# A change to a kernel

A Trainium2 kernel in Tile. Each change is traced through the code before it is run; then its result is given, and at the end why.

## The inputs

From the reference program:

~~~python
D_MODEL = 2048
BATCH = 1
SEQ = 256
DEPTH = 1
D_HEAD = 128
NSA_HEADS = 8
NSA_KV_GROUPS = 2
NSA_Q_PER_KV = NSA_HEADS // NSA_KV_GROUPS
SB_HEADS = 8
MIX_WIDTH = (NSA_HEADS + SB_HEADS) * D_HEAD
NSA_KV_WIDTH = NSA_KV_GROUPS * D_HEAD
IN_WIDTHS = (NSA_HEADS * D_HEAD,) + (NSA_KV_WIDTH,) * 6 + (NSA_HEADS * 3,) + (SB_HEADS * D_HEAD,) * 3
IN_COLS = sum(IN_WIDTHS)
CMP_LEN = 32
CMP_STRIDE = 16
SEL_LEN = 64
SEL_TOPK = 16
WINDOW = 512
Q_BLOCK = 128
T5_BUCKETS = 32
T5_MAX_DIST = 128
N_MEM = 256
MEM_HEADS = 4
MEM_HEAD_DIM = 128
PEER_N_KEYS = 128
PEER_N_EXPERTS = PEER_N_KEYS * PEER_N_KEYS
PEER_HEADS = 8
PEER_TOPK = 16
PEER_D_KEY = 256
PEER_TOK_BLOCK = 128
RMS_EPS = 1e-6
NEG_INF = -1e30
BIG = 1e9
kernel_name = 'hybrid_nsa_stickbreak_peer'
_drawn_inputs = setup_inputs
def setup_inputs(seed: int = 0) -> dict:
    key = jax.random.key(seed)
    ks = jax.random.split(key, 24)
    def nrm(k, shape, scale):
        return jax.random.normal(k, shape, jnp.float32) * scale
    def gain(k, shape):
        return 1.0 + 0.02 * jax.random.normal(k, shape, jnp.float32)
    L = DEPTH
    return {
        'x': nrm(ks[0], (BATCH, SEQ, D_MODEL), 1.0),
        'mem': nrm(ks[1], (BATCH, N_MEM, D_MODEL), 1.0),
        't5_table': nrm(ks[2], (T5_BUCKETS, NSA_HEADS), 0.2),
        'norm_mix': gain(ks[3], (L, D_MODEL)),
        'w_in': nrm(ks[4], (L, D_MODEL, IN_COLS), D_MODEL ** -0.5),
        'cmp_pos_k': nrm(ks[5], (L, CMP_LEN, D_HEAD), 0.02),
        'cmp_w1_k': nrm(ks[6], (L, CMP_LEN * D_HEAD, D_HEAD), (CMP_LEN * D_HEAD) ** -0.5),
        'cmp_w2_k': nrm(ks[7], (L, D_HEAD, D_HEAD), D_HEAD ** -0.5),
        'cmp_pos_v': nrm(ks[8], (L, CMP_LEN, D_HEAD), 0.02),
        'cmp_w1_v': nrm(ks[9], (L, CMP_LEN * D_HEAD, D_HEAD), (CMP_LEN * D_HEAD) ** -0.5),
        'cmp_w2_v': nrm(ks[10], (L, D_HEAD, D_HEAD), D_HEAD ** -0.5),
        'w_out': nrm(ks[11], (L, MIX_WIDTH, D_MODEL), MIX_WIDTH ** -0.5),
        'norm_mem_q': gain(ks[12], (L, D_MODEL)),
        'norm_mem_kv': gain(ks[13], (L, D_MODEL)),
        'w_mem_q': nrm(ks[14], (L, D_MODEL, MEM_HEADS * MEM_HEAD_DIM), D_MODEL ** -0.5),
        'w_mem_k': nrm(ks[15], (L, D_MODEL, MEM_HEADS * MEM_HEAD_DIM), D_MODEL ** -0.5),
        'w_mem_v': nrm(ks[16], (L, D_MODEL, MEM_HEADS * MEM_HEAD_DIM), D_MODEL ** -0.5),
        'w_mem_o': nrm(ks[17], (L, MEM_HEADS * MEM_HEAD_DIM, D_MODEL), (MEM_HEADS * MEM_HEAD_DIM) ** -0.5),
        'norm_ffn': gain(ks[18], (L, D_MODEL)),
        'peer_w_q': nrm(ks[19], (L, D_MODEL, PEER_HEADS * PEER_D_KEY), D_MODEL ** -0.5),
        'peer_sub_keys': nrm(ks[20], (L, PEER_HEADS, 2, PEER_N_KEYS, PEER_D_KEY // 2), (PEER_D_KEY // 2) ** -0.5),
        'peer_u': nrm(ks[21], (L, PEER_N_EXPERTS, D_MODEL), D_MODEL ** -0.5),
        'peer_v': nrm(ks[22], (L, PEER_N_EXPERTS, D_MODEL), (PEER_HEADS * PEER_TOPK) ** -0.5),
        'norm_final': gain(ks[23], (D_MODEL,)),
    }
def setup_inputs(seed=0):
    import zlib
    import numpy as np
    out = dict(_drawn_inputs(seed))
    spreads = {}
    factors = {'norm_mix': 5.058,
     'cmp_pos_k': 8.0,
     'cmp_pos_v': 8.0,
     'norm_mem_q': 8.0,
     'norm_mem_kv': 8.0,
     'norm_ffn': 54.727,
     'norm_final': 8.292}
    for name, (base, spread) in spreads.items():
        noise = np.random.default_rng([zlib.crc32(name.encode()), seed]).standard_normal(out[name].shape)
        drawn = base * np.exp(spread * noise) if base else spread * noise
        out[name] = __import__('jax').numpy.asarray(drawn.astype(out[name].dtype))
    for name, factor in factors.items():
        out[name] = (out[name] * factor).astype(out[name].dtype)
    return out
~~~

## The kernel

This version passes the check below. Parts that the changes do not touch are left out, as marked.

~~~python
import math
from contextlib import ExitStack
import numpy as np
import concourse.bass as bass
import concourse.tile as tile
from concourse import mybir
# ... lines 7 to 12 stand in the diff
AX = mybir.AxisListType
T = 256
D = 2048
KD = D // 128
DH = 128
SCALE = DH ** -0.5
EPS = 1e-6
NEG = -1e30
N_CMP = 15
HALF = 1024
RAW, HI, LO = 4, 3, 3
# ... lines 24 to 33 stand in the diff
    def __init__(self, tc, a):
        self.tc, self.nc, self.a = tc, tc.nc, a
        self.written = ([], [])
        self.spread = {}
    def raw(self, src):
        t = self.st.tile([128, 4 * W], F32, tag="raw", name="raw", bufs=RAW)[:, :HALF]
        self.nc.sync.dma_start(t, src)
        return t
    def split(self, src, eng=None):
        return self.parts(self.raw(src), eng)
    def parts(self, raw, eng=None):
        nc = self.nc
        hi = self.st.tile([128, HALF], F32R, tag="hi", name="hi", bufs=HI)
# ... lines 47 to 52 stand in the diff
        for n, k in enumerate(ks):
            mm(ps, hi[:, n * m:(n + 1) * m], pair[:, k, :], start=first and n == 0, stop=False)
        for n, k in enumerate(ks):
            mm(ps[:, T:], lo[:, n * m:(n + 1) * m], pair[:, k, :T], start=False,
               stop=last and n == len(ks) - 1)
    def fm_short(self, ps, hi, lo, pair, ks, off):
        mm = self.nc.tensor.matmul
        for n, k in enumerate(ks):
            w = hi[:, off + n * 128:off + (n + 1) * 128]
            mm(ps, w, pair[:, k, :T], start=n == 0, stop=False)
            mm(ps, w, pair[:, k, T:], start=False, stop=False)
        for n, k in enumerate(ks):
            mm(ps, lo[:, off + n * 128:off + (n + 1) * 128], pair[:, k, :T], start=False,
               stop=n == len(ks) - 1)
    def fm_block(self, tiles, pair, engs=(None, None)):
        ps = self.acc([128, 2 * T])
        for hf in range(2):
            hi, lo = self.split(tiles[hf], engs[hf])
            self.fm_mm(ps, hi, lo, pair, range(hf * 8, hf * 8 + 8), hf == 0, hf == 1)
        return ps
    def join(self, ps, out):
        nc = self.nc
        nc.scalar.activation(out, ps[:, T:], AF.Copy)
# ... lines 76 to 78 left out
    def tm_block(self, tiles, pair, hook=None):
        mm = self.nc.tensor.matmul
        ps = [self.acc([128, 512]) for _ in range(2)]
        for q in range(8):
            if hook:
                hook(q)
            hi, lo = self.split(tiles[q])
            for n in range(2):
                k = 2 * q + n
                for tb in range(2):
                    xh = pair[:, k, tb * 128:(tb + 1) * 128]
                    xl = pair[:, k, T + tb * 128:T + (tb + 1) * 128]
                    mm(ps[tb], xh, hi[:, n * 512:(n + 1) * 512], start=k == 0, stop=False)
                    mm(ps[tb], xl, hi[:, n * 512:(n + 1) * 512], start=False, stop=False)
            for n in range(2):
                k = 2 * q + n
                for tb in range(2):
                    xh = pair[:, k, tb * 128:(tb + 1) * 128]
                    mm(ps[tb], xh, lo[:, n * 512:(n + 1) * 512], start=False, stop=k == KD - 1)
        return ps
    def make_pair(self, pair, k, src, g):
        nc = self.nc
        nc.scalar.activation(pair[:, k, :T], src, AF.Copy, scale=g)
        nc.vector.scalar_tensor_tensor(pair[:, k, T:], src, g, pair[:, k, :T].bitcast(F32),
                                       op0=ALU.mult, op1=ALU.subtract)
    def rsqrt(self, v, y, tmp):
# ... lines 105 to 109 left out
        nc.vector.tensor_scalar(tmp, tmp, -0.5, 1.5, op0=ALU.mult, op1=ALU.add)
        nc.vector.tensor_mul(y, y, tmp)
    def rstd_rows(self, ssq, out, tag="sm", bufs=1):
# ... lines 113 to 116 left out
        nc.vector.tensor_scalar(v, ps, 1.0 / D, EPS, op0=ALU.mult, op1=ALU.add)
        self.rsqrt(v, out, t)
    def square_sum(self, src, ssq, first, pool):
        nc = self.nc
        sq = pool.tile([128, 4, T], F32, tag="v_sb", name="sq")
        nc.scalar.activation(sq, src, AF.Square)
        nc.gpsimd.tensor_add(sq[:, :2, :], sq[:, :2, :], sq[:, 2:, :])
        if first:
# ... lines 125 to 128 left out
    def run(self):
        nc, tc, a = self.nc, self.tc, self.a
        with ExitStack() as top:
            enter = top.enter_context
            self.accs = ExitStack()
            self.accp = self.accs.enter_context(tc.tile_pool(name="accp", bufs=3, space=bass.MemoryType.PSUM))
            self.cst = enter(tc.tile_pool(name="cst", bufs=1))
            self.dram = enter(tc.tile_pool(name="dram", bufs=1, space=bass.MemoryType.DRAM))
            self.st = enter(tc.tile_pool(name="st", bufs=1))
# ... lines 138 to 151 stand in the diff
                         for part, (n, (lo, hi)) in enumerate(zip(ROWS, PARTS))]
            self.table = self.dram.tile([128 * 128 * T, 1], F32, name="table")
            self.by_key = self.table.rearrange("(j x) o -> j (x o)", j=128)
            self.front()
            self.peer()
    def front(self):
        nc, tc, a = self.nc, self.tc, self.a
        with ExitStack() as es:
            fp = es.enter_context(tc.tile_pool(name="fp", bufs=1))
# ... lines 161 to 169 left out
            def mem_pair(q):
                if q > 1 and q % 2 == 0:
                    self.square_sum(memT[:, 2 * q - 4:2 * q, :], ssq, q == 2, fp)
                if q % 2 == 0:
                    cs = slice(2 * q, 2 * q + 4)
# ... lines 175 to 183 left out
            for tb in range(2):
                nc.scalar.activation(vm[:, tb, :], p[tb], AF.Copy)
# ... lines 186 to 225 left out
            for tb in range(2):
                nc.scalar.activation(vt[:, tb, :], p[tb], AF.Copy, scale=rstd_t[:, tb:tb + 1])
# ... lines 228 to 237 left out
            for part in range(2):
                for r in range(0, ROWS[part], 7 * 128):
                    n = min(7, (ROWS[part] - r) // 128)
                    todo.append((self.rows[part][r:r + n * 128, :].rearrange("(p n) w -> p (n w)", n=n), n * W))
            def clear(after):
                if todo:
                    dst, n = todo.pop(0)
                    ins = nc.gpsimd.dma_start(dst, zero[:, :n])
                    tc.add_manual_dep(ins.ins, after.ins.name, SYNC, reason="not before there is room")
            for cb in range(2):
                p = self.tm_block([a["w_vsb"][cb, q] for q in range(8)], xp)
                for tb in range(2):
                    nc.scalar.activation(v_sb[:, tb, cb * 512:(cb + 1) * 512], p[tb], AF.Copy,
                                         scale=rstd_t[:, tb:tb + 1])
# ... lines 252 to 255 left out
            for h in range(8):
                qk = []
                for n in range(2):
# ... lines 259 to 262 left out
                    qk.append(t)
                after = self.stick(h, qk[0], qk[1], v_sb, sbm, tri, op)
                for _ in range(2):
                    clear(after)
# ... lines 267 to 271 left out
            for b in range(KD):
                p = self.fm_block(a["w_out"][b], op)
                t = fp.tile([128, T], F32, tag="half", name="half", bufs=2)
                nc.scalar.activation(t, p[:, T:], AF.Copy)
                nc.vector.tensor_add(hT[:, b, :], hT[:, b, :], p[:, :T])
                after = nc.vector.tensor_add(hT[:, b, :], hT[:, b, :], t)
                clear(after)
# ... lines 279 to 283 left out
            scale = fp.tile([128, 2], F32, name="scale_q")
            self.rstd_columns(ssq, scale)
            nc.vector.tensor_scalar_mul(scale, scale, SCALE)
            neg = fp.tile([128, 2], F32, name="scale_n")
            nc.vector.tensor_scalar_mul(neg, scale, -1.0)
            om = fp.tile([128, 4, 2 * T], F32R, tag="om", name="pair_om")
            qms = []
            for h in range(4):
# ... lines 292 to 294 left out
                self.mem_head(h, qm, scale, neg, kmT, vm, om)
            ssq = self.rstd
            self.x3 = self.pb.tile([128, KD, 2 * T], F32R, tag="pairb", name="pair_f")
            for b2 in range(8):
                hi, lo = self.split(a["w_mem_o"][b2], nc.gpsimd if b2 % 2 else None)
                for n in range(2):
                    b = 2 * b2 + n
                    p = self.acc([128, T])
                    self.fm_short(p, hi, lo, om, range(4), n * 512)
# ... lines 304 to 309 left out
    def rstd_columns(self, ssq, out, tag="sm", bufs=1):
        nc = self.nc
        p = self.ps.tile([128, 2], F32, tag=tag, name="ps_col", bufs=bufs)
        for tb in range(2):
# ... lines 314 to 316 left out
        nc.vector.tensor_scalar(v, p, 1.0 / D, EPS, op0=ALU.mult, op1=ALU.add)
        self.rsqrt(v, out, t)
    def bias_table(self):
# ... lines 320 to 322 left out
        hot = fp.tile([32, 512], F32, tag="l", name="hot", bufs=2)
        nc.gpsimd.dma_start(hot, a["bucket"])
# ... lines 325 to 327 left out
        nc.tensor.matmul(p, tab, hot, start=True, stop=True)
# ... lines 329 to 333 left out
        for tb in range(2):
            src = bass.AP(tensor=dr.tensor, offset=dr.offset + 128 - tb * 128, ap=[[1, 128], [512, 8], [1, T]])
            nc.gpsimd.dma_start(rev[:, tb], src)
# ... lines 337 to 341 left out
        def turned():
            for tb in range(2):
                for h in range(0, 8, 2):
                    p = self.ps.tile([128, 2, T], F32, tag="lg", name="ps_turn", bufs=2)
                    nc.tensor.matmul(p, turn, rev[:, tb, h:h + 2, :], start=True, stop=True)
                    nc.scalar.activation(self.bias[:, tb, h:h + 2, :], p, AF.Copy)
# ... lines 348 to 355 left out
    def compress(self, kT, which, consts):
# ... lines 357 to 359 left out
        for m in range(2):
            for g in range(2):
                src = kT[:, g, m * 16:m * 16 + 240].rearrange("p (c q) -> p q c", q=16)
# ... lines 363 to 390 left out
    def gates(self, xp):
        nc, a, fp = self.nc, self.a, self.fp
        src = fp.tile([128, KD * 24], F32, tag="l", name="wg", bufs=2)
        nc.sync.dma_start(src, a["w_gate"])
        hi = self.st.tile([128, HALF], F32R, tag="hi", name="wgh", bufs=HI)[:, :KD * 24]
        nc.scalar.activation(hi, src, AF.Copy)
        lo = self.st.tile([128, HALF], F32R, tag="lo", name="wgl", bufs=LO)[:, :KD * 24]
        nc.vector.tensor_tensor(out=lo, in0=src, in1=hi.bitcast(F32), op=ALU.subtract)
        p = self.acc([24, 2 * T])
        self.fm_mm(p, hi, lo, xp, range(KD), True, True, m=24)
# ... lines 401 to 405 left out
        for tb in range(2):
# ... lines 407 to 410 left out
    def softmax_rows(self, l, n, s, gate, e):
        nc, fp = self.nc, self.fp
        m = fp.tile([128, 4], F32, tag="m", name="m", bufs=3)
        nc.vector.tensor_reduce(out=m[:, :n], in_=l, axis=AX.X, op=ALU.max, negate=True)
# ... lines 415 to 424 left out
    def nsa(self, g, tb, qT, kv, vt, gates, op):
        nc, fp, ps = self.nc, self.fp, self.ps
        s = (tb + 1) * 128
        tq = slice(tb * 128, (tb + 1) * 128)
# ... lines 429 to 431 left out
        for n, name in enumerate(("k_slc", "k_win")):
            l = fp.tile([128, 4, T], F32, tag="l", name="l", bufs=2)
            for r2 in range(2):
                pl = ps.tile([128, 2, T], F32, tag="lg", name="ps_l", bufs=2)
                for r in range(2):
                    nc.tensor.matmul(pl[:, r, :s], qT[:, g * 4 + r2 * 2 + r, tq], kv[name][:, g, :s],
                                     start=True, stop=True)
                nc.vector.scalar_tensor_tensor(l[:, r2 * 2:r2 * 2 + 2, :s], pl[:, :, :s], self.qscale[:, tb:tb + 1],
                                               self.bias[:, tb, g * 4 + r2 * 2:g * 4 + r2 * 2 + 2, :s],
                                               op0=ALU.mult, op1=ALU.add)
            e = fp.tile([128, 4, T], F32, tag="p", name="e", bufs=2)
            self.softmax_rows(l[:, :, :s], 4, s, gt[:, g * 4:g * 4 + 4, n + 1], e)
            for sb in range(tb + 1):
# ... lines 445 to 449 left out
                nc.scalar.activation(eT, pt, AF.Copy)
# ... lines 451 to 454 left out
        for r in range(4):
            nc.tensor.matmul(pl[:, r, :N_CMP], qT[:, g * 4 + r, tq], self.kc[:, g * N_CMP:(g + 1) * N_CMP],
                             start=True, stop=True)
        l = fp.tile([128, 4, 16], F32, tag="lc", name="lc")
        nc.vector.scalar_tensor_tensor(l[:, :, :N_CMP], pl[:, :, :N_CMP], self.qscale[:, tb:tb + 1],
                                       self.bias[:, tb, g * 4:g * 4 + 4, 31::16], op0=ALU.mult, op1=ALU.add)
# ... lines 461 to 471 left out
        nc.scalar.activation(eT[:N_CMP], pt[:N_CMP], AF.Copy)
        nc.tensor.matmul(po, self.vc[:, g, :], eT[:N_CMP], start=False, stop=True)
        po4 = po.rearrange("p (h t) -> p h t", h=4)
        self.out_pair(op, slice(g * 4, g * 4 + 4), tq, po4)
    def out_pair(self, op, hs, tq, src):
        nc = self.nc
        hi = op[:, hs, tq]
        nc.scalar.activation(hi, src, AF.Copy)
        return nc.vector.tensor_tensor(out=op[:, hs, T + tq.start:T + tq.stop], in0=src, in1=hi.bitcast(F32),
                                       op=ALU.subtract)
    def stick(self, h, q, k, v_sb, sbm, tri, op):
# ... lines 483 to 488 left out
        nc.vector.scalar_tensor_tensor(z, pz[:, :384], SCALE, sbm, op0=ALU.mult, op1=ALU.add)
        u = w("z2")
        nc.scalar.activation(u, z, AF.Abs)
        nc.scalar.activation(u, u, AF.Exp, scale=-1.0)
        nc.scalar.activation(u, u, AF.Ln, bias=1.0)
        sp = u
        nc.vector.scalar_tensor_tensor(sp, z, 0.0, u, op0=ALU.max, op1=ALU.add)
# ... lines 496 to 504 left out
        return self.out_pair(op, 8 + h, slice(0, T), po[:, :256])
    def mem_head(self, h, qm, scale, neg, kmT, vm, om):
        nc, fp, ps = self.nc, self.fp, self.ps
        pl = ps.tile([128, 2, T], F32, tag="lg", name="ps_ml", bufs=2)
        for tb in range(2):
            nc.tensor.matmul(pl[:, tb, :], qm[:, tb * 128:(tb + 1) * 128], kmT[:, h, :], start=True, stop=True)
        m = fp.tile([128, 2], F32, tag="mm", name="mm", bufs=2)
        nc.vector.tensor_reduce(out=m, in_=pl, axis=AX.X, op=ALU.max)
# ... lines 513 to 515 left out
        for tb in range(2):
            nc.scalar.activation(e[:, tb, :], pl[:, tb, :], AF.Exp, bias=m[:, tb:tb + 1], scale=scale[:, tb:tb + 1],
                                 accum_out=z[:, tb:tb + 1])
        nc.vector.reciprocal(z, z)
        for tb in range(2):
# ... lines 521 to 527 left out
        nc.scalar.activation(eT, pt, AF.Copy)
# ... lines 529 to 532 left out
        self.out_pair(om, h, slice(0, T), po[:, :256])
    def peer(self):
        nc, tc, a = self.nc, self.tc, self.a
        with ExitStack() as es:
            self.ba = ba = es.enter_context(tc.tile_pool(name="ba", bufs=1, reuse_waits="tile"))
            self.gw = es.enter_context(tc.tile_pool(name="gw", bufs=1, reuse_waits="tile"))
            self.buf = []
# ... lines 540 to 548 left out
            def some(n):
                for _ in range(n):
                    if puts:
                        puts.pop(0)()
            with ExitStack() as e2:
                ps = self.ps = e2.enter_context(tc.tile_pool(name="ups", bufs=2, reuse_waits="tile", space=bass.MemoryType.PSUM))
                pieces = []
                with tc.tile_pool(name="tk", bufs=1, reuse_waits="tile") as tk:
# ... lines 557 to 563 left out
                    i16 = self.i16 = self.iota[:, :16]
                    for h in range(8):
# ... lines 566 to 568 left out
                        for p2 in range(2):
# ... lines 570 to 572 left out
                            pq.append(q)
                            if pieces:
                                pieces.pop(0)()
# ... lines 576 to 579 left out
                    while pieces:
                        self.u_chunk(c, False)
                        c += 1
                        pieces.pop(0)()
                        some(4)
                    assert c <= 8 * GROUP, c
                self.bb = bb = es.enter_context(tc.tile_pool(name="bb", bufs=1, reuse_waits="tile"))
                for b in range(8):
                    self.hidden_tile(bb)
# ... lines 589 to 595 stand in the diff
                first = (end + 18 + GROUP - 1) // GROUP * GROUP
                early = list(range(0, first, 4))
                done = {}
                part = 0
                late = []
                while c < 128:
                    if c % GROUP == 3 and c + 5 >= first and c + 5 < 128:
                        self.table_read(self.buf[(c + 5) // GROUP][:, :, :T], c + 5)
                    if c >= end + 14 and early:
                        g = early.pop(0)
                        t = self.st.tile([128, 4 * W], F32, tag="raw", name="gates", bufs=RAW)
                        t = t[:, :4 * T].rearrange("p (i t) -> p i t", t=T)
                        self.table_read(t, g)
                        done.setdefault(c + 1, []).append((g, t))
                    self.u_chunk(c, c >= first)
# ... lines 611 to 620 stand in the diff
                        part = 1
                    if part == 1 and not late and not self.sets:
                        for k in range(11):
                            self.fetch(k)
                    for _ in range(4):
                        if late:
                            late.pop(0)()
                assert part == 1 and self.sets and not late and not puts
            self.accs.close()
            self.v_phase()
    def hidden_tile(self, pool):
        t = pool.tile([128, GROUP, W], F32, tag="hb", name="hb", bufs=8)
        g = len(self.buf)
        self.nc.sync.dma_start(t[:, :, T:].bitcast(U32), self.a["number"][:, g * GROUP:(g + 1) * GROUP, :])
        self.buf.append(t)
    def table_read(self, dst, i):
        n = dst.shape[1]
        ins = self.nc.gpsimd.dma_start(dst, self.by_key[:, i * T:(i + n) * T].rearrange("j (i t) -> j i t", t=T))
        for old in self.spread.values():
            for w in old:
                self.tc.add_manual_dep(ins.ins, w.ins.name, SYNC, reason="gates of the table")
    def u_chunk(self, i, gated, engs=(None, None)):
        nc, a = self.nc, self.a
        p = self.fm_block(a["U"][i], self.x3, engs)
        dst = self.buf[i // GROUP][:, i % GROUP, :T]
        t = self.gw.tile([128, T], F32, tag="a", name="ut", bufs=2) if gated else dst
        self.join(p, t)
        nc.vector.tensor_mul(t, t, self.rstd)
# ... lines 649 to 668 stand in the diff
        return p
    def lists(self, part, pool, tag, bufs):
        nc, tc, cl = self.nc, self.tc, self.cl
        lo, hi = PARTS[part]
# ... lines 673 to 705 stand in the diff
                out=self.rows[part], out_offset=bass.IndirectOffsetOnAxis(ap=where[:, i - lo:i - lo + 1], axis=0),
                in_=self.buf[i // GROUP][:, i % GROUP, :], in_offset=None,
                bounds_check=ROWS[part] + n * 128 - 1, oob_is_err=False)
            tc.declare_no_dep(ins.ins, group="rows%d" % part, reason="rows of their own")
            tc.add_to_no_dep_group("rows%d" % part, ins.ins)
            self.written[part].append(ins)
            return ins
        return [(lambda i=i: write(i)) for i in range(lo, hi)]
    def topk_pieces(self, h, tb, pq, sk):
        nc, tk = self.nc, self.tk
        st = {}
        w = lambda shape, tag, dt=F32, bufs=2: tk.tile(shape, dt, tag=tag, name=tag, bufs=bufs)
        def best16(src, n, val, idx):
            nc.vector.max(out=val[:, 0:8], in_=src)
            nc.vector.max_index(out=idx[:, 0:8], in_max=val[:, 0:8], in_values=src)
            rest = w([128, 256], "rest")
            nc.vector.match_replace(out=rest[:, :n], in_to_replace=val[:, 0:8], in_values=src, imm_value=-3.0e38)
            nc.vector.max(out=val[:, 8:16], in_=rest[:, :n])
            nc.vector.max_index(out=idx[:, 8:16], in_max=val[:, 8:16], in_values=rest[:, :n])
        def keys():
# ... lines 726 to 728 left out
            st["s"] = w([128, 2, 128], "s")
            nc.scalar.activation(st["s"], p, AF.Copy, scale=self.rstd_c[:, tb:tb + 1])
            st["v"] = w([128, 2, 16], "v")
            st["i"] = w([128, 2, 16], "i", U32)
            for n in range(2):
                best16(st["s"][:, n, :], 128, st["v"][:, n, :], st["i"][:, n, :])
        def pairs():
            v = st["v"]
            cand = w([128, 16, 16], "cand")
            nc.vector.tensor_tensor(out=cand, in0=v[:, 0, :].unsqueeze(2).to_broadcast([128, 16, 16]),
                                    in1=v[:, 1, :].unsqueeze(1).to_broadcast([128, 16, 16]), op=ALU.add)
            st["bs"] = w([128, 16], "bs")
            st["bi"] = w([128, 16], "bi", U32)
            best16(cand.rearrange("p a b -> p (a b)"), 256, st["bs"], st["bi"])
        def gate():
            bs = st["bs"]
# ... lines 745 to 751 left out
            st["f"] = f = w([128, 2, 16], "if")
            nc.vector.tensor_copy(f, st["i"])
            ab = w([128, 2, 16], "ab", U32)
            nc.vector.tensor_scalar(ab[:, 0, :], st["bi"], 4, None, op0=ALU.logical_shift_right)
            nc.vector.tensor_scalar(ab[:, 1, :], st["bi"], 15, None, op0=ALU.bitwise_and)
            st["abf"] = w([128, 2, 16], "abf")
            nc.vector.tensor_copy(st["abf"], ab)
        def ids():
            key = w([128, 2, 16], "key")
            for n in range(2):
                eq = w([128, 16, 16], "eq")
                nc.vector.tensor_tensor(out=eq, in0=st["abf"][:, n, :].unsqueeze(2).to_broadcast([128, 16, 16]),
                                        in1=self.i16.unsqueeze(1).to_broadcast([128, 16, 16]), op=ALU.is_equal)
                nc.vector.tensor_tensor(out=eq, in0=eq, in1=st["f"][:, n, :].unsqueeze(1).to_broadcast([128, 16, 16]),
                                        op=ALU.mult)
                nc.vector.tensor_reduce(out=key[:, n], in_=eq, axis=AX.X, op=ALU.add)
            nc.vector.scalar_tensor_tensor(key[:, 0], key[:, 1], 128.0, key[:, 0], op0=ALU.mult, op1=ALU.add)
            hs = slice(h * 16, (h + 1) * 16)
            nc.vector.tensor_scalar(self.spot[tb][:, hs], key[:, 0], float(T), self.token[:, tb:tb + 1],
                                    op0=ALU.mult, op1=ALU.add)
            nc.vector.tensor_copy(self.place[tb][:, hs], self.spot[tb][:, hs])
        def sums():
            hs = slice(h * 16, (h + 1) * 16)
# ... lines 775 to 777 left out
            else:
                d = w([128, 16 * 112], "dup", bufs=1)[:, :16 * n].rearrange("p (a b) -> p a b", b=n)
                nc.vector.tensor_tensor(out=d, in0=self.spot[tb][:, hs].unsqueeze(2).to_broadcast([128, 16, n]),
                                        in1=self.spot[tb][:, :n].unsqueeze(1).to_broadcast([128, 16, n]),
                                        op=ALU.is_equal)
                nc.vector.tensor_tensor(out=d, in0=d, in1=self.gate[tb][:, :n].unsqueeze(1).to_broadcast([128, 16, n]),
                                        op=ALU.mult)
                t = w([128, 16], "dsum")
                nc.vector.tensor_reduce(out=t, in_=d, axis=AX.X, op=ALU.add)
                nc.vector.tensor_add(self.total[tb][:, hs], t, self.gate[tb][:, hs])
            self.puts.extend((lambda s=s: self.put_gate(h, tb, s)) for s in range(h * 16, (h + 1) * 16))
        def first():
# ... lines 790 to 796 left out
        return [first, second, third]
    def put_gate(self, h, tb, s):
        tc = self.tc
        ins = self.nc.gpsimd.indirect_dma_start(
            out=self.table, out_offset=bass.IndirectOffsetOnAxis(ap=self.place[tb][:, s:s + 1], axis=0),
            in_=self.total[tb][:, s:s + 1], in_offset=None, bounds_check=128 * 128 * T - 1, oob_is_err=False)
        tc.declare_no_dep(ins.ins, group="gates", reason="places of their own, or ordered by hand")
        tc.add_to_no_dep_group("gates", ins.ins)
        for w in self.spread.get((h - 1, tb), []):
            tc.add_manual_dep(ins.ins, w.ins.name, SYNC, reason="the same place")
        self.spread.setdefault((h, tb), []).append(ins)
# ... lines 808 to 817 stand in the diff
            self.seq += [x[1:] for x in sorted(todo)]
            self.ends.append(len(self.seq))
    def after(self, ins, part):
        assert len(self.written[part]) == PARTS[part][1] - PARTS[part][0]
        for w in self.written[part]:
# ... lines 823 to 829 stand in the diff
        if (part, cls) not in self.index:
            t = self.cl.tile([128, CAPS[part][cls]], U32, name="index%d%d" % (part, cls))
            ins = nc.gpsimd.dma_start(t.unsqueeze(2), self.listed(part, cls)[:, :, T:T + 1].bitcast(U32))
            self.after(ins, part)
            self.index[part, cls] = t
        raw = self.homes[i].tile([128, GROUP * W], F32, tag="hb", name="vrows", bufs=8)[:, :D]
        nc.gpsimd.indirect_dma_start(
            out=raw, out_offset=None, in_=self.a["V"],
            in_offset=bass.IndirectOffsetOnAxis(ap=self.index[part, cls][:, k:k + 1], axis=0),
            bounds_check=16383, oob_is_err=False)
        self.sets[i] = raw
    def v_phase(self):
        nc, tc, a = self.nc, self.tc, self.a
        fin = self.pb.tile([128, 4, D], F32, tag="pairb", name="fin")
        res = fin[:, 0:2, :].rearrange("p a d -> p (a d)").rearrange("p (k t) -> p k t", k=KD)
        gain = fin[:, 2, :]
        vw = self.gw
        mm = nc.tensor.matmul
        with ExitStack() as es:
# ... lines 849 to 855 stand in the diff
            def products(tb, hf, h, vh, vl, last=False):
                hh, hl = h
                first = not started[tb]
                for q in range(2):
                    mm(out[tb][hf * 2 + q], hh, vh[:, q * 512:(q + 1) * 512], start=first, stop=False)
                for q in range(2):
                    mm(out[tb][hf * 2 + q], hl, vh[:, q * 512:(q + 1) * 512], start=False, stop=False)
                for q in range(2):
                    ins = mm(out[tb][hf * 2 + q], hh, vl[:, q * 512:(q + 1) * 512], start=False, stop=last)
                if hf == 1:
                    started[tb] = True
                return ins
            def hidden_pair(src):
                n = src.shape[-1]
                hh = vw.tile([128, T], F32R, tag="a", name="hh", bufs=2)[:, :n]
                nc.scalar.activation(hh, src, AF.Copy)
# ... lines 872 to 901 stand in the diff
                first = at[0]
                while at[0] < self.ends[upto]:
                    block(at[0])
                    if at[0] - first >= after and beside:
                        ins = beside.pop(0)()
                        tc.add_manual_dep(ins.ins, self.last_lo.ins.name, SYNC, reason="one per block")
                    at[0] += 1
            bank(0)
            with psum("cps") as cps:
                late = self.lists(1, cps, "sc", 2)
                tot = cps.tile([128, 2], F32, name="ps_over")
# ... lines 913 to 919 stand in the diff
                nc.vector.tensor_copy(self.flag, flag)
            nc.gpsimd.dma_start(res, self.hres)
            nc.gpsimd.dma_start(gain, a["norm_final"].partition_broadcast(128))
            run(0, late, 3)
            bank(1)
            run(1, late)
            self.rest(hidden_pair, products)
            for tb in range(2):
                for k in range(KD):
                    mm(out[tb][k // 4][:, k % 4 * 128:(k % 4 + 1) * 128], res[:, k, tb * 128:(tb + 1) * 128],
                       self.ident, start=False, stop=False)
            run(2)
            one = vw.tile([128, 1], F32, tag="fy", name="one", bufs=2)
# ... lines 933 to 935 left out
            sq = self.st.tile([128, HALF], F32, tag="hi", name="sq", bufs=HI)[:, :512]
            def squares(tb):
                z = vw.tile([128, 4], F32, tag="fz", name="fz", bufs=2)
# ... lines 939 to 941 left out
            def root(z):
                v = vw.tile([128, 1], F32, tag="fv", name="fv", bufs=2)
                nc.vector.tensor_reduce(out=v, in_=z, axis=AX.X, op=ALU.add)
                nc.vector.tensor_scalar(v, v, 1.0 / D, EPS, op0=ALU.mult, op1=ALU.add)
                y = vw.tile([128, 1], F32, tag="fy", name="fy", bufs=2)
                t = vw.tile([128, 1], F32, tag="ft", name="ft", bufs=2)
                self.rsqrt(v, y, t)
                return y
            def store(tb, q):
                cs = slice(q * 512, (q + 1) * 512)
# ... lines 952 to 954 left out
            for q in range(4):
                cs = slice(q * 512, (q + 1) * 512)
                nc.vector.tensor_mul(og[:, cs], out[0][q], gain[:, cs])
            y = root(z)
            for q in range(4):
                cs = slice(q * 512, (q + 1) * 512)
                if q % 2:
                    nc.scalar.activation(og[:, cs], og[:, cs], AF.Copy, scale=y)
# ... lines 963 to 968 left out
            for q in (3, 0, 1, 2):
                cs = slice(q * 512, (q + 1) * 512)
                if q == 3:
                    nc.scalar.activation(og[:, cs], out[1][q], AF.Copy, scale=y)
                    nc.gpsimd.tensor_mul(og[:, cs], og[:, cs], gain[:, cs])
                else:
                    nc.vector.scalar_tensor_tensor(og[:, cs], out[1][q], y, gain[:, cs], op0=ALU.mult, op1=ALU.mult)
                store(1, q)
    def rest(self, hidden_pair, products):
        nc, tc, a, cl = self.nc, self.tc, self.a, self.cl
        V2 = a["V"].rearrange("e (n d) -> (e n) d", n=2)
        count = nc.values_load(self.flag[0:1, 0:1], min_val=0, max_val=16384)
        with tc.If(count > 0):
            order = self.st.tile([128, HALF], F32R, tag="lo", name="order", bufs=LO).bitcast(F32)[:, :128]
            nc.sync.dma_start(order, a["order"])
            for part, (lo, hi) in enumerate(PARTS):
                n = hi - lo
                x = cl.tile([128, n], F32, tag="x", name="rest_x")
                nc.vector.tensor_scalar(x, order[:, :n], self.over[:, part:part + 1], float(BIG),
                                        op0=ALU.is_ge, op1=ALU.mult)
                nc.vector.scalar_tensor_tensor(x, order[:, :n], float(ROWS[part]), x, op0=ALU.add, op1=ALU.add)
                at = cl.tile([128, n], U32, tag="where", name="rest_at")
                nc.vector.tensor_copy(at, x)
                for j in range(n):
                    t = self.st.tile([128, 4 * W], F32, tag="raw", name="rest_h", bufs=RAW)
                    nc.vector.memset(t[:, :W], 0.0)
                    ins = nc.gpsimd.indirect_dma_start(
                        out=t[:, :W], out_offset=None, in_=self.rows[part],
                        in_offset=bass.IndirectOffsetOnAxis(ap=at[:, j:j + 1], axis=0),
                        bounds_check=ROWS[part] + n * 128 - 1, oob_is_err=False)
                    h = hidden_pair(t[:, :T])
                    idf = self.gw.tile([128, 1], F32, tag="idf", name="idf", bufs=2)
                    nc.vector.tensor_copy(idf, t[:, T:T + 1].bitcast(U32))
                    for hf in range(2):
                        e2 = self.gw.tile([128, 1], F32, tag="e2", name="e2", bufs=2)
                        nc.vector.tensor_scalar(e2, idf, 2.0, float(hf), op0=ALU.mult, op1=ALU.add)
                        e2i = self.gw.tile([128, 1], U32, tag="e2i", name="e2i", bufs=2)
                        nc.vector.tensor_copy(e2i, e2)
                        raw = self.st.tile([128, 4 * W], F32, tag="raw", name="rest_v", bufs=RAW)[:, :HALF]
                        nc.gpsimd.indirect_dma_start(
                            out=raw, out_offset=None, in_=V2,
                            in_offset=bass.IndirectOffsetOnAxis(ap=e2i, axis=0),
                            bounds_check=32767, oob_is_err=False)
                        vh, vl = self.parts(raw)
                        for tb in range(2):
                            products(tb, hf, [y[:, tb * 128:(tb + 1) * 128] for y in h], vh, vl)
# ... lines 1015 to 1023 left out
def _bucket(n):
# ... lines 1025 to 1027 left out
    return np.where(n < 16, n, np.minimum(large, 31))
def arrays_of(x, mem, t5_table, norm_mix, w_in, cmp_pos_k, cmp_w1_k, cmp_w2_k, cmp_pos_v, cmp_w1_v,
# ... lines 1030 to 1034 left out
    q, kc, vc, ks, vs, kw, vw, gate, qs, kb, vb = np.split(
        w, np.cumsum([1024, 256, 256, 256, 256, 256, 256, 24, 1024, 1024]), axis=1)
# ... lines 1037 to 1044 left out
    r["w_v"] = _tm(np.concatenate([vs, vw], 1))
# ... lines 1046 to 1063 left out
    r["iota"] = np.tile(np.arange(128, dtype=f), (128, 1))
    dist = 255 - np.arange(512)
    r["bucket"] = ((np.arange(32)[:, None] == _bucket(dist)[None]) & (dist >= 0)).astype(f)
    r["future"] = np.tile(np.where(dist >= 0, 0.0, NEG).astype(f), (8, 1))
    i = np.arange(128)
    diag = np.where(i[None, :] > i[:, None], 0.0, NEG).astype(f)
# ... lines 1070 to 1072 left out
    r["number"] = np.zeros((128, 128, W - T), np.uint32)
# ... lines 1074 to 1090 left out
~~~

## The check

Each version is built for the chip and then run in the instruction-level simulator with its race detector on. The run must end, and the outputs must be finite and agree with the reference within bounds. A version can fail by a data race, a semaphore race, a deadlock, NaN or inf, wrong values, a read of memory that it has not written, or a refusal by the build. The simulator fills memory that was never written with NaN and refuses most reads of bytes that still belong to an earlier tile. Tile gives a tile its slot at its first write; tiles of one tag take their slots in the order in which the code first writes them, while other ready work may be reordered; a deadlock over slots is found when the kernel is built.

## Change 1, to the kernel above

~~~diff
--- before.py
+++ after.py
@@ -7,6 +7,7 @@
 F32 = mybir.dt.float32
 F32R = mybir.dt.float32r
 U32 = mybir.dt.uint32
+BF16 = mybir.dt.bfloat16
 SYNC = mybir.DependencyInfo(mybir.DependencyClass.Sync, mybir.DependencyReason.DATA)
 AF = mybir.ActivationFunctionType
 ALU = mybir.AluOpType
@@ -24,10 +25,11 @@
 GROUP = 8
 W = 258
 PARTS = ((0, 88), (88, 128))
-CAPS = ((22, 22, 17), (10, 10, 8))
+ONE0, ONE1, FEW0, FEW1, ALL = range(5)
+CAPS = ((16, 16, 5, 5, 16), (8, 7, 3, 3, 8))
 BASE, ROWS = [], []
 for caps in CAPS:
-    BASE.append([0, caps[0] * 128, (caps[0] + caps[1]) * 128])
+    BASE.append([sum(caps[:j]) * 128 for j in range(5)])
     ROWS.append(sum(caps) * 128)
 BIG = 1 << 20
 class Layer:
@@ -47,6 +49,13 @@
         nc.scalar.activation(hi, raw, AF.Copy)
         lo = self.st.tile([128, HALF], F32R, tag="lo", name="lo", bufs=LO)
         self.last_lo = (eng or nc.vector).tensor_tensor(out=lo, in0=raw, in1=hi.bitcast(F32), op=ALU.subtract)
+        return hi, lo
+    def scaled(self, raw, val):
+        nc = self.nc
+        hi = self.st.tile([128, HALF], F32R, tag="hi", name="hi", bufs=HI)
+        nc.scalar.activation(hi, raw, AF.Copy, scale=val)
+        lo = self.st.tile([128, HALF], F32R, tag="lo", name="lo", bufs=LO)
+        self.last_lo = nc.vector.scalar_tensor_tensor(lo, raw, val, hi.bitcast(F32), op0=ALU.mult, op1=ALU.subtract)
         return hi, lo
     def fm_mm(self, ps, hi, lo, pair, ks, first, last, m=128):
         mm = self.nc.tensor.matmul
@@ -138,14 +147,14 @@
             self.pb = enter(tc.tile_pool(name="pb", bufs=1))
             c = self.cst
             self.ident = c.tile([128, 128], F32, name="ident")
-            self.iota = c.tile([128, 128], F32, name="iota")
+            self.iota = c.tile([128, 16], F32, name="iota")
             self.ones = c.tile([128, 128], F32, name="ones")
             self.gs = c.tile([128, 4, KD], F32, name="gs")
             self.rstd = c.tile([128, T], F32, name="rstd")
             self.rstd_c = c.tile([128, 2], F32, name="rstd_c")
             nc.gpsimd.dma_start(self.gs, a["gains"])
             nc.gpsimd.dma_start(self.ident, a["ident"])
-            nc.gpsimd.dma_start(self.iota, a["iota"])
+            nc.gpsimd.dma_start(self.iota, a["iota"][:, :16])
             nc.vector.memset(self.ones, 1.0)
             self.hres = self.dram.tile([128, KD, T], F32, name="hres")
             self.rows = [self.dram.tile([n + (hi - lo) * 128, W], F32, name="rows%d" % part)
@@ -589,7 +598,7 @@
                 cl = self.cl = es.enter_context(tc.tile_pool(name="cl", bufs=1, reuse_waits="tile"))
                 self.before = cl.tile([128, 128], F32, name="before")
                 nc.gpsimd.dma_start(self.before, a["before"])
-                self.peak = cl.tile([128, 2, 128], F32, name="peak")
+                self.count = cl.tile([128, 2, 128], F32, name="count")
                 self.over = cl.tile([128, 2], F32, name="over")
                 self.plan()
                 end = c + (len(puts) + 3) // 4
@@ -611,10 +620,10 @@
                     for g, t in done.pop(c, []):
                         d = self.buf[g // GROUP][:, g % GROUP:g % GROUP + 4, :T]
                         nc.vector.tensor_mul(d, d, t)
-                        self.peaks(g, g + 4)
+                        self.counts(g, g + 4)
                     some(4)
                     if c >= first and (c % 4 == 3 or c >= 124):
-                        self.peaks(c if c >= 124 else c - 3, c + 1)
+                        self.counts(c if c >= 124 else c - 3, c + 1)
                     c += 1
                     if part == 0 and c >= PARTS[0][1] and not early and not done:
                         late = self.lists(0, ps, "sc", 2)
@@ -649,20 +658,24 @@
         nc.scalar.activation(t, t, AF.Gelu_apprx_tanh)
         if gated:
             nc.vector.tensor_mul(dst, dst, t)
-    def peaks(self, lo, hi):
+    def counts(self, lo, hi):
         b, lo0 = lo // GROUP, lo // GROUP * GROUP
-        for tb in range(2):
-            self.nc.vector.tensor_reduce(out=self.peak[:, tb, lo:hi],
-                                         in_=self.buf[b][:, lo - lo0:hi - lo0, tb * 128:(tb + 1) * 128],
-                                         axis=AX.X, op=ALU.max, apply_absolute_value=True)
+        for i in range(lo, hi, 2):
+            n = min(2, hi - i)
+            t = self.gw.tile([128, 2, T], BF16, tag="b", name="signs", bufs=2)[:, :n, :]
+            self.nc.scalar.activation(t, self.buf[b][:, i - lo0:i - lo0 + n, :T], AF.Sign)
+            self.nc.vector.tensor_reduce(out=self.count[:, :, i:i + n],
+                                         in_=t.rearrange("p i (b t) -> p b i t", b=2),
+                                         axis=AX.X, op=ALU.add, apply_absolute_value=True)
     def ranks(self, flags, n, k, pool, tag, bufs):
         nc, cl = self.nc, self.cl
-        p = pool.tile([128, 2, 128], F32, tag=tag, name="ps_tot", bufs=bufs)
+        p = pool.tile([128, 4, 128], F32, tag=tag, name="ps_tot", bufs=bufs)
         for j in range(k):
             nc.tensor.matmul(p[:n, j, :], flags[:, j, :], self.ones, start=True, stop=True)
-        tot = cl.tile([128, 2, 128], F32, tag="tot", name="tot")
+        tot = self.st.tile([128, 4 * W], F32, tag="raw", name="tot", bufs=RAW)
+        tot = tot[:, :512].rearrange("p (k e) -> p k e", k=4)
         nc.vector.tensor_copy(tot[:n, :k], p[:n, :k])
-        p = pool.tile([128, 2, 128], F32, tag=tag, name="ps_rank", bufs=bufs)
+        p = pool.tile([128, 4, 128], F32, tag=tag, name="ps_rank", bufs=bufs)
         for j in range(k):
             nc.tensor.matmul(p[:, j, :n], self.before, flags[:, j, :], start=True, stop=False)
             nc.tensor.matmul(p[:, j, :n], tot[:n, j, :], self.before[:n, :n], start=False, stop=True)
@@ -673,33 +686,35 @@
         n = hi - lo
         v = nc.vector
         cap, base = CAPS[part], BASE[part]
-        t = lambda tag, k=2: cl.tile([128, k, n], F32, tag=tag, name=tag)
-        f = t("f")
-        v.tensor_scalar(f, self.peak[:, :, lo:hi], 0.0, None, op0=ALU.not_equal)
+        t = lambda tag, k: cl.tile([128, k, n], F32, tag=tag, name=tag)
+        c = self.count[:, :, lo:hi]
         both = t("both", 1)
-        v.tensor_mul(both[:, 0], f[:, 0], f[:, 1])
-        v.tensor_sub(f[:, 0], f[:, 0], both[:, 0])
-        v.tensor_sub(f[:, 1], f[:, 1], both[:, 0])
-        p = self.ranks(f, n, 2, pool, tag, bufs)
-        ok = t("ok")
+        v.tensor_mul(both[:, 0], c[:, 0], c[:, 1])
+        f, ok = t("f", 4), t("ok", 4)
         for j in range(2):
+            v.scalar_tensor_tensor(ok[:, j], both[:, 0], 0.0, c[:, j], op0=ALU.is_equal, op1=ALU.mult)
+        v.tensor_scalar(f[:, 0:2], ok[:, 0:2], 1.0, None, op0=ALU.is_equal)
+        v.tensor_scalar(f[:, 2:4], ok[:, 0:2], 2.0, None, op0=ALU.is_ge)
+        v.tensor_scalar(both[:, 0], both[:, 0], 0.0, None, op0=ALU.is_gt)
+        p = self.ranks(f, n, 4, pool, tag, bufs)
+        for j in range(4):
             v.scalar_tensor_tensor(ok[:, j], p[:, j, :n], float(cap[j] * 128), f[:, j], op0=ALU.is_lt, op1=ALU.mult)
         v.tensor_sub(f, f, ok)
-        for j in range(2):
+        for j in range(4):
             v.scalar_tensor_tensor(ok[:, j], p[:, j, :n], float(base[j] - BIG), ok[:, j], op0=ALU.add, op1=ALU.mult)
-        for j in range(2):
+        for j in range(4):
             v.tensor_add(both[:, 0], both[:, 0], f[:, j])
         p = self.ranks(both, n, 1, pool, tag, bufs)
-        limit = float(cap[2] * 128)
-        x = t("x", 1)
-        v.tensor_scalar(x[:, 0], p[:, 0, :n], limit, ROWS[part] - limit - base[2], op0=ALU.is_ge, op1=ALU.mult)
-        v.scalar_tensor_tensor(x[:, 0], p[:, 0, :n], float(base[2] - BIG), x[:, 0], op0=ALU.add, op1=ALU.add)
-        v.tensor_mul(x[:, 0], x[:, 0], both[:, 0])
-        for j in range(2):
-            v.tensor_add(x[:, 0], x[:, 0], ok[:, j])
-        v.tensor_scalar(x[:, 0], x[:, 0], float(BIG), None, op0=ALU.add)
+        limit = float(cap[ALL] * 128)
+        x = f[:, 0]
+        v.tensor_scalar(x, p[:, 0, :n], limit, ROWS[part] - limit - base[ALL], op0=ALU.is_ge, op1=ALU.mult)
+        v.scalar_tensor_tensor(x, p[:, 0, :n], float(base[ALL] - BIG), x, op0=ALU.add, op1=ALU.add)
+        v.tensor_mul(x, x, both[:, 0])
+        for j in range(4):
+            v.tensor_add(x, x, ok[:, j])
+        v.tensor_scalar(x, x, float(BIG), None, op0=ALU.add)
         where = cl.tile([128, n], U32, tag="where", name="where")
-        v.tensor_copy(where, x[:, 0])
+        v.tensor_copy(where, x)
         v.tensor_reduce(out=self.over[:, part:part + 1], in_=both[:, 0], axis=AX.X, op=ALU.add)
         def write(i):
             ins = nc.gpsimd.indirect_dma_start(
@@ -808,10 +823,11 @@
     def plan(self):
         self.seq, self.ends, self.sets, self.index = [], [], {}, {}
         self.homes = ([self.ba] * 8 + [self.bb] * 3 + [self.ba] * 8 + [self.bb] * 5) * 4
-        a0, a1, a2 = CAPS[0]
-        b0, b1, b2 = CAPS[1]
-        for lists in (((0, 0, 0, 11),), ((0, 0, 11, a0), (0, 1, 0, a1), (0, 2, 0, a2)),
-                      ((1, 0, 0, b0), (1, 1, 0, b1 - 4), (1, 2, 0, b2)), ((1, 1, b1 - 4, b1),)):
+        a, b = CAPS
+        for lists in (((0, ONE0, 0, 6), (0, FEW0, 0, a[FEW0])),
+                      ((0, ONE0, 6, a[ONE0]), (0, ONE1, 0, a[ONE1]), (0, FEW1, 0, a[FEW1]), (0, ALL, 0, a[ALL])),
+                      ((1, ONE0, 0, b[ONE0]), (1, ONE1, 0, b[ONE1] - 3), (1, FEW0, 0, b[FEW0]), (1, ALL, 0, b[ALL])),
+                      ((1, ONE1, b[ONE1] - 3, b[ONE1]), (1, FEW1, 0, b[FEW1]))):
             todo = []
             for part, cls, lo, hi in lists:
                 todo += [((k + 0.5 - lo) / (hi - lo), part, cls, k) for k in range(lo, hi)]
@@ -823,7 +839,7 @@
             self.tc.add_manual_dep(ins.ins, w.ins.name, SYNC, reason="rows of the lists")
     def listed(self, part, cls):
         n, r = CAPS[part][cls], BASE[part][cls]
-        return self.rows[part][r:r + n * 128, :].rearrange("(p n) w -> p n w", n=n)
+        return self.rows[part][r:r + n * 128, :].rearrange("(k p) w -> p k w", p=128)
     def fetch(self, i):
         nc = self.nc
         part, cls, k = self.seq[i]
@@ -849,7 +865,7 @@
             psum = lambda n: tc.tile_pool(name=n, bufs=1, reuse_waits="tile", space=bass.MemoryType.PSUM)
             out = []
             started = [False, False]
-            left = [sum(c[tb] + c[2] for c in CAPS) for tb in range(2)]
+            left = [sum(c[ONE0 + tb] + c[FEW0 + tb] + c[ALL] for c in CAPS) for tb in range(2)]
             def bank(tb):
                 ps = es.enter_context(psum("vps%d" % tb))
                 out.append([ps.tile([128, 512], F32, name="out%d%d" % (tb, q)) for q in range(4)])
@@ -872,30 +888,46 @@
                 hl = vw.tile([128, T], F32R, tag="b", name="hl", bufs=2)[:, :n]
                 nc.vector.tensor_tensor(out=hl, in0=src, in1=hh.bitcast(F32), op=ALU.subtract)
                 return hh, hl
-            rows = {}
-            def load(part, cls, k):
-                if k % 4 == 0:
-                    n = min(4, CAPS[part][cls] - k)
+            rows = []
+            def load(i):
+                if i % 4 == 0:
                     t = self.st.tile([128, 4 * W], F32, tag="raw", name="listed", bufs=RAW)
-                    ins = nc.sync.dma_start(t[:, :n * W].rearrange("p (n w) -> p n w", w=W),
-                                            self.listed(part, cls)[:, k:k + n, :])
-                    self.after(ins, part)
-                    rows[part, cls] = t
-                return rows[part, cls][:, k % 4 * W:(k % 4 + 1) * W]
+                    rows[:] = [t[:, k * W:(k + 1) * W] for k in range(4)]
+                    for k in range(min(4, len(self.seq) - i)):
+                        part, cls, n = self.seq[i + k]
+                        ins = nc.sync.dma_start(rows[k], self.listed(part, cls)[:, n, :])
+                        self.after(ins, part)
+                return rows[i % 4]
             def block(i):
                 part, cls, k = self.seq[i]
                 if i + 11 < len(self.seq):
                     self.fetch(i + 11)
                 raw = self.sets.pop(i)
-                listed = load(part, cls, k)
-                tbs = (cls,) if cls < 2 else (0, 1)
+                listed = load(i)
+                tbs = (0, 1) if cls == ALL else (cls % 2,)
                 for tb in tbs:
                     left[tb] -= 1
-                h = hidden_pair(listed[:, :T] if cls == 2 else listed[:, cls * 128:(cls + 1) * 128])
+                if cls < FEW0:
+                    src = listed[:, cls * 128:(cls + 1) * 128]
+                    val = vw.tile([128, 1], F32, tag="ft", name="val", bufs=2)
+                    nc.vector.tensor_reduce(out=val, in_=src, axis=AX.X, op=ALU.add)
+                    hot = vw.tile([128, T], F32R, tag="a", name="hot", bufs=2)[:, :128]
+                    nc.vector.tensor_scalar(hot, src, 0.0, None, op0=ALU.not_equal)
+                    for hf in range(2):
+                        vh, vl = self.scaled(raw[:, hf * HALF:(hf + 1) * HALF], val)
+                        tb = tbs[0]
+                        first, last = not started[tb], left[tb] == 0
+                        for q in range(2):
+                            mm(out[tb][hf * 2 + q], hot, vh[:, q * 512:(q + 1) * 512], start=first, stop=False)
+                        for q in range(2):
+                            mm(out[tb][hf * 2 + q], hot, vl[:, q * 512:(q + 1) * 512], start=False, stop=last)
+                    started[tb] = True
+                    return
+                h = hidden_pair(listed[:, :T] if cls == ALL else listed[:, tbs[0] * 128:(tbs[0] + 1) * 128])
                 for hf in range(2):
                     vh, vl = self.parts(raw[:, hf * HALF:(hf + 1) * HALF])
                     for tb in tbs:
-                        tq = slice(tb * 128, (tb + 1) * 128) if cls == 2 else slice(0, 128)
+                        tq = slice(tb * 128, (tb + 1) * 128) if cls == ALL else slice(0, 128)
                         products(tb, hf, [x[:, tq] for x in h], vh, vl, left[tb] == 0)
             at = [0]
             def run(upto, beside=[], after=0):
@@ -913,7 +945,7 @@
                 nc.tensor.matmul(tot, self.ones, self.over, start=True, stop=True)
                 for part in range(2):
                     nc.vector.tensor_scalar(self.over[:, part:part + 1], tot[:, part:part + 1],
-                                            -128.0 * CAPS[part][2], 0.0, op0=ALU.add, op1=ALU.max)
+                                            -128.0 * CAPS[part][ALL], 0.0, op0=ALU.add, op1=ALU.max)
                 flag = self.cl.tile([128, 1], F32, name="flag")
                 nc.vector.tensor_add(flag, self.over[:, 0:1], self.over[:, 1:2])
                 self.flag = self.cl.tile([128, 1], mybir.dt.int32, name="flag_i")
~~~

### Trace

1. Hunks in order.
- `BF16` is named.
- `CAPS` has five classes; `BASE` holds prefix sums; `ROWS` = 58·128 and 29·128.
- New `scaled`: tags `hi`, `lo`, scalar `val`.
- `iota` shrinks to [128,16].
- `peak` becomes `count`, same shape; calls renamed.
- `counts`: `Sign` into a bf16 tile of `gw` tag `b`, then an add-reduce.
- `ranks`: PSUM tiles [128,4,128]; `tot` moves to tag `raw`.
- `lists`: four flag planes; `x` aliases `f[:, 0]`.
- `plan`: new sequence.
- `listed`: layout `(k p) w`.
- `left` sums three classes.
- `load(i)`: four sequence entries per `raw` tile; `block` gains a one-hot path with `val` (tag `ft`) and `hot` (tag `a`).
- The overflow limit uses `CAPS[part][ALL]`.

2. Are all listed rows zeroed? `todo` takes steps of 7·128 rows: ⌈58/7⌉ = 9 and ⌈29/7⌉ = 5, so 14 entries for the rows. `clear` runs 16 times in the `stick` loop and 16 times in the `w_out` loop. All are consumed. A zero row gives index 0, `val` 0 and `hot` 0, so it adds nothing.

3. `iota`. The printed reader is `self.iota[:, :16]`, inside the new tile. Lines left out may hold other readers; none is printed.

4. `counts`. `lo` is a multiple of 4, or 124..127 singly. For (4,8): i = 4, 6 read `buf[0][:, 4:6]` and `[:, 6:8]`. For (124,125): n = 1, index 4 of `buf[15]`. No pair crosses a group of 8.
The tile is 2·256·2 = 1024 B, equal to `hl` ([128,256] F32R) on tag `b`, both with `bufs=2`. The rearranged input is [p,2,n,128] and the output `count[:, :, i:i+n]` is [p,2,n] in fp32, so the sum is not kept in bf16. The Trainium skill (ScalarE: Activation LUTs) lists sign among its functions. On absolute value combined with add, the Trainium skill does not say. A −0 product has |sign| 0. The calls sit where `peaks` sat, so columns 0..87 are written before `lists(0)` and 88..127 before `lists(1)`.

5. `ranks`, PSUM. 4·128·4 = 2048 B is exactly one bank, and the old 1024 B tile was padded to one. In `v_phase`: `vps0` 4 banks, `sc` 2, `ps_over` 1, total 7 of 8.
Do four groups in one bank disturb each other? Group j runs `start=True` then `start=False, stop=True` before j+1 starts. The Trainium skill (PSUM) states that matmuls complete in program order and that a starting matmul clears bits, not data. Finished planes keep their values.

6. `tot` on tag `raw`. `tot[:n, :k]` is written and `tot[:n, j, :]` with j < k is read. `lists(0)` is called only when `not early and not done`, so no `gates` tile waits on later code. Its writer depends only on earlier chunks, and its readers follow directly. In `lists(1)` no `listed` tile exists yet. No slot cycle forms.

7. `lists` arithmetic. `ok[:, 0:2]` = c_j where the product c0·c1 is 0. `f[0:2]` flags count 1 and `f[2:4]` flags count ≥ 2; `both` becomes product > 0. The classes are disjoint and cover every non-zero row. All four `ok` planes are written from `p` and `f` before `tensor_sub(f, f, ok)`. Leftovers are added into `both` before `x = f[:, 0]` is overwritten, and Tile tracks that on the tile `f`.
Part 0 bases are 0, 2048, 4096, 4736, 5376; limit 2048; ROWS 7424. Rank 2048 in ALL maps to 2048 + 5376 + (7424 − 2048 − 5376) = 7424, the first spare row. The spare area has n·128 rows, enough for any rank. Unflagged rows give BIG, dropped by `bounds_check`. All values stay below 2^24.

8. `plan`. The stages hold 6+5 = 11, 10+16+5+16 = 47, 8+4+3+8 = 23, 3+3 = 6; `ends` = 11, 58, 81, 87, and 87 = 58 + 29. `homes` has 96 entries. Stage 0 has only ONE0 and FEW0, both tb 0, so `out[1]` is untouched before `bank(1)`. The 11 early fetches are all part 0.

9. Does the assert in `after` hold? Part 1 has 40 writes. `run(0, late, 3)` issues them after blocks 3..10 (8), `run(1)` after blocks 11..42 (32). The first part 1 fetch is entry 58 at block 47; the first part 1 load is at block 56. Both come after block 42.

10. `load`. Block 0 loads 0..3, block 56 loads 56..59, block 84 loads `min(4, 3)` = 84..86. Each slice is written by its own DMA before its read, with `self.after(ins, part)` per entry. Index and row both go through `listed`, so partition p of entry k is row r + k·128 + p in both.
New: 58 % 4 = 2, so the tile of block 56 is still live across `self.rest` and its `tc.If`, which allocates `raw` tiles. Does that deadlock? One of 4 slots is held. Inside, `rest_h` is read by `hidden_pair` and `idf` only, and each `rest_v` by `parts` only; every reader directly follows its writer. Three slots suffice, since a tile takes a free slot at its first write. The held tile's DMAs depend on part 0 and part 1 writes, all traced before the `If`.

11. One-hot path. The row has one non-zero in `src`, so `val` is that value and `hot` marks its token. hotᵀ·(hi + lo) with hi + lo = val·V gives the same sum as the three-product form. `scaled` uses a [128,1] fp32 SBUF scale on ScalarE and a pointer scalar on VectorE, all from partition 0, with SBUF outputs. `val` lives through two halves and `hot` through eight matmuls; both tags have two slots and are freed within the block. `last_lo` is set, so the manual dependency in `run` has a target.

12. Start and stop flags. Block 0 is ONE0 (0.5/6 < 0.5/5): `first` is true for both halves, covering banks 0..3 once each, and `started` is set after the loop. For tb 1 the first block is ONE1 (0.5/16, sorted before ALL), also starting four banks. The ALL block after it sees both started. `left` = 37 + 19 = 56 for tb 0, ending in stage 2, and 37 + 18 = 55 for tb 1, ending in stage 3. The residual matmuls fall between start and stop.

13. Space. `f` and `ok` grow by 704 B each; `tot` frees 1024 B, `iota` 448 B; four more small index tiles appear. The net is a few hundred bytes at most; the total cannot be formed from the printed lines.

14. Weighing. No certain fault was found. The riskiest new access is the `listed` tile of block 56 held across `tc.If(count > 0)`; `bufs=RAW` with `RAW` = 4 leaves three slots for a body whose tiles free at once. Lesser risks are a build refusal of the new reduce, tight SBUF space, or an unseen `iota` reader. The version is expected to pass.

Verdict before the run: it passes the check (chance of passing: 66 in 100).

### Result

The version deadlocked.

~~~text
DeadlockException: Deadlock detected!
Tile vrows_24195 (needed by I-24198, InstDMACopy from kernel.py::852) is waiting for a slot of tag 'hb' of pool 'ba' (bufs=8); all of that tag's slots are held by vrows_16164, vrows_16211, vrows_16237, vrows_16277, vrows_16301, vrows_16334, vrows_16358, vrows_16398.
Tile vrows_24503 (needed by I-24506, InstDMACopy from kernel.py::852) is waiting for a slot of tag 'hb' of pool 'bb' (bufs=8); all of that tag's slots are held by vrows_16138, vrows_16422, vrows_16451, vrows_24102, vrows_24126, vrows_24166, vrows_24449, vrows_24477.
Tile rest_h_16513 (needed by I-16505, BassTileConditionalBlock from kernel.py::1013) is waiting for a slot of tag 'raw' of pool 'st' (bufs=4); only 1 of that tag's slots is held (by listed_16426), but this control-flow block can't start until as many are free as its body uses.
If the tiles on a line above must be live at the same time, raise bufs= for their tag or give some of them another tag.
  line 1119, in kernel: with tile.TileContext(nc, schedule_with_timeline_sim=True) as tc:
~~~

## Trying a fix

Step 10 of the trace counted the tile of block 56 as live across the `If`, but held three slots enough. The message refutes that: the block wants all of tag `raw`'s 4, and `listed_16426` keeps 1. The full `hb` pools are likely only fetches queued behind it. Groups have to end at entry 58.

~~~diff
--- before.py
+++ after.py
@@ -891,12 +891,14 @@
             rows = []
             def load(i):
-                if i % 4 == 0:
+                cut = self.ends[1]
+                start, stop = (0, cut) if i < cut else (cut, len(self.seq))
+                if (i - start) % 4 == 0:
                     t = self.st.tile([128, 4 * W], F32, tag="raw", name="listed", bufs=RAW)
                     rows[:] = [t[:, k * W:(k + 1) * W] for k in range(4)]
-                    for k in range(min(4, len(self.seq) - i)):
+                    for k in range(min(4, stop - i)):
                         part, cls, n = self.seq[i + k]
                         ins = nc.sync.dma_start(rows[k], self.listed(part, cls)[:, n, :])
                         self.after(ins, part)
-                return rows[i % 4]
+                return rows[(i - start) % 4]
             def block(i):
                 part, cls, k = self.seq[i]
~~~

Block 56 now loads only entries 56 and 57, both read before `self.rest`; block 58 opens a fresh tile after it, and the last group is entry 86 alone. No `listed` tile then crosses the conditional block, so all 4 slots can free. No tile or byte is added, and part 1 rows are read later than before. What remains is a hidden second fault: the sign count, the one-hot values or a race that the build error kept from running. Chance of passing: 82 in 100.

The patched version passed the check.

The run confirms that ending a group at entry 58 cures the deadlock, and no second fault showed in the simulator; the patched version was not run on a chip. The patch leaves every `vrows` tile as it was and the build now ends, so the two `hb` lines were no deadlock of their own. Two remarks of the try need correcting. One more `listed` tile is made, 23 against 22, in the same four slots, so only the bytes are unchanged. Not all part 1 rows are read later: entries 58 and 59 move from block 56 to block 58, but entries 60 and 61 move forward from block 60 to block 58. All five classes and the one-hot path stay. Given up is loading entries 58 and 59 ahead of `self.rest`. Another tag for `rest_h` and `rest_v` might also do, at the price of SBUF space.

## Why change 1 failed

The message gives the deciding rule: a control-flow block waits, as one unit, for as many free slots of a tag as its body uses. The held tile cannot be released first, because its last readers are in blocks 58 and 59 of `run(2)`. They write tiles of tags `a` and `b` of pool `gw`, as `hidden_pair` does in the body, and tiles of one tag are first written in the order of the code. The removed `load(part, cls, k)` grouped rows per list, and every part 0 list ended before `self.rest`, so no group reached past it.

On a chip. The build stops while the instructions are being ordered, so no program exists and nothing reaches a chip.

The trace in hindsight. Step 10 found the right tile and closed it wrongly: "Three slots suffice, since a tile takes a free slot at its first write." That treats the body of `tc.If` as straight-line code, and no line was quoted for it. The remark on the held tile's DMAs checked its writers, but a slot is freed only after its readers, and those in blocks 58 and 59 come after the `If`.

The body was printed: it makes (88 + 40)·3 = 384 tiles of `tag="raw"` with `bufs=RAW`, reason enough to expect it to use all four slots. Step 14 named this the riskiest access and repeated the false closure. The counts in steps 2, 8, 9 and 12 hold on recount.

To carry over. When a change regroups loads so that one tile serves several blocks, check whether a group straddles a `tc.If` whose body makes tiles of the same tag, in a loop or not. A single slot held by a tile that is read after the block can keep the block from starting.
